# A change to a kernel

A Trainium2 kernel in Tile. Each change is traced through the code before it is run; then its result is given, and at the end why.

## The inputs

From the reference program:

~~~python
D_MODEL = 1024
BATCH = 1
SEQ = 512
DEPTH = 2
CHUNK = 64
D_MIX = D_MODEL
GLA_DV = 96
GLA_DK = 48
GLA_WIDTH = 3 * D_MODEL // 8
GLA_HEADS = GLA_WIDTH // GLA_DV
GLA_KEY_WIDTH = GLA_HEADS * GLA_DK
GLA_GATE_RANK = 16
GLA_GATE_TAU = 16.0
CONV_WIDTH = D_MODEL // 4
CONV_KERNEL = 31
ATT_HEAD_DIM = 64
ATT_WIDTH = 3 * D_MODEL // 8
ATT_HEADS = ATT_WIDTH // ATT_HEAD_DIM
ATT_LEFT_CHUNKS = 8
ATT_BAND_CHUNKS = ATT_LEFT_CHUNKS + 1
ATT_BAND = ATT_BAND_CHUNKS * CHUNK
MAX_REL_DIST = 128
N_REL = 2 * MAX_REL_DIST + 1
D_FF = 4 * D_MODEL
EPS = 1e-6
NEG_INF = -1e30
IN_SIZES = (
    GLA_KEY_WIDTH,
    GLA_KEY_WIDTH,
    GLA_WIDTH,
    GLA_WIDTH,
    GLA_GATE_RANK,
    2 * CONV_WIDTH,
    ATT_WIDTH,
    ATT_WIDTH,
    ATT_WIDTH,
)
D_IN = int(sum(IN_SIZES))
IN_SPLITS = [int(s) for s in np.cumsum(IN_SIZES)[:-1]]
kernel_name = "hybrid_gla_conformer_chunkattn_encoder"
_first_inputs = setup_inputs
_narrow_inputs = setup_inputs
~~~

The reference program's inputs, by name, type and shape:

~~~text
x: float32 [1, 512, 1024]
norm_mix: float32 [2, 1024]
w_in: float32 [2, 1024, 2832]
w_gla_gate: float32 [2, 16, 192]
b_gla_gate: float32 [2, 192]
gla_norm: float32 [2, 384]
w_dw: float32 [2, 31, 256]
b_dw: float32 [2, 256]
conv_ln_g: float32 [2, 256]
conv_ln_b: float32 [2, 256]
rel_bias: float32 [2, 6, 257]
w_out: float32 [2, 1024, 1024]
norm_ffn: float32 [2, 1024]
w_up: float32 [2, 1024, 4096]
w_down: float32 [2, 4096, 1024]
norm_final: float32 [1024]
~~~

## The kernel

This version passes the check below. Parts that the changes do not touch are left out, as marked.

~~~python
# ... lines 1 to 4 stand in the diff
from concourse._compat import with_exitstack
F32 = mybir.dt.float32
F32R = mybir.dt.float32r
AF = mybir.ActivationFunctionType
ALU = mybir.AluOpType
AX = mybir.AxisListType
P = 128
DM = 1024
T = 512
NT = T // P
KT = DM // P
DEPTH = 2
CHUNK = 64
NCH = T // CHUNK
GH, GDK, GDV = 4, 48, 96
GP = 64
GTAU = 16.0
CW, CK = 256, 31
AH, AD = 6, 64
FF = 4 * DM
# ... lines 25 to 34 stand in the diff
def encoder_kernel(
# ... lines 36 to 41 stand in the diff
    wtc: bass.AP,
    cols_d: bass.AP,
    wgate: bass.AP,
    gnorm: bass.AP,
    relx: bass.AP,
    nfin: bass.AP,
    consts: bass.AP,
    out: bass.AP,
):
    nc = tc.nc
    cp = ctx.enter_context(tc.tile_pool(name="cp", bufs=1))
    wp = ctx.enter_context(tc.tile_pool(name="wp", bufs=1))
    sp = ctx.enter_context(tc.tile_pool(name="sp", bufs=1))
    pp = ctx.enter_context(tc.tile_pool(name="pp", bufs=1, space=bass.MemoryType.PSUM))
    def s_tile(name, dt=F32):
        return sp.tile([P, T], dt, tag="s", bufs=50, name=name)
    def small(shape, name):
        return sp.tile(shape, F32, tag="sm", bufs=32, name=name)
    def mm_ps(name):
        return pp.tile([P, T], F32, tag="mm", bufs=3, name=name)
    def aux_ps(name):
        return pp.tile([P, T], F32, tag="aux", bufs=5, name=name)
    hT = [cp.tile([P, T], F32, name=f"hT{k}") for k in range(KT)]
    kc = cp.tile([P, NK], F32, name="kc")
# ... lines 66 to 83 stand in the diff
        return hi, lo
    def split(full, name):
        hi = s_tile(f"{name}h", F32R)
        lo = s_tile(f"{name}l", F32R)
        nc.scalar.copy(out=hi, in_=full)
        nc.vector.tensor_tensor(out=lo, in0=full, in1=hi.bitcast(F32), op=ALU.subtract)
        return hi, lo
    def scaled_split(kt, gcol, name):
        hi = s_tile(f"{name}h", F32R)
        lo = s_tile(f"{name}l", F32R)
        nc.scalar.activation(out=hi, in_=hT[kt], func=AF.Copy, scale=gcol)
        nc.vector.scalar_tensor_tensor(
            out=lo, in0=hT[kt], scalar=gcol, in1=hi.bitcast(F32), op0=ALU.mult, op1=ALU.subtract
        )
        return hi, lo
    def add_square(kt, ss, name):
        if kt == 0:
            nc.scalar.activation(out=ss, in_=hT[kt], func=AF.Square)
        else:
            sq = s_tile(f"{name}sq")
            nc.scalar.activation(out=sq, in_=hT[kt], func=AF.Square)
            nc.gpsimd.tensor_tensor(out=ss, in0=ss, in1=sq, op=ALU.add)
    def group(ps, w, x, kts, first, last, m=P):
        hi, lo = w
        n = len(kts)
        for i, kt in enumerate(kts):
            xh, xl = x[kt]
            sl = slice(i * m, (i + 1) * m)
            nc.tensor.matmul(out=ps, lhsT=hi[:, sl], rhs=xh, start=first and i == 0, stop=False)
            nc.tensor.matmul(out=ps, lhsT=hi[:, sl], rhs=xl, start=False, stop=False)
            nc.tensor.matmul(out=ps, lhsT=lo[:, sl], rhs=xh, start=False, stop=last and i == n - 1)
    def col_sums(src, name, scale, w=ones):
        pc = aux_ps(f"{name}pc")
# ... lines 117 to 126 left out
    def rsqrt(v, n, name):
        y = small([P, n], f"{name}y")
        t = small([P, n], f"{name}t")
        nc.scalar.activation(out=t, in_=v, func=AF.Ln)
        nc.scalar.activation(out=y, in_=t, func=AF.Exp, scale=-0.5)
        r = small([P, n], f"{name}r")
        u = small([P, n], f"{name}u")
        nc.vector.tensor_tensor(out=u, in0=y, in1=y, op=ALU.mult)
        nc.vector.tensor_tensor(out=u, in0=u, in1=v, op=ALU.mult)
        nc.vector.tensor_scalar(out=u, in0=u, scalar1=-0.5, scalar2=1.5, op0=ALU.mult, op1=ALU.add)
        nc.vector.tensor_tensor(out=r, in0=y, in1=u, op=ALU.mult)
        return r
    def bcast(c, name):
        dg = s_tile(f"{name}dg")
        for j in range(NT):
            nc.vector.tensor_scalar(
                out=dg[:, j * P : (j + 1) * P], in0=ident, scalar1=c[:, j : j + 1],
                scalar2=None, op0=ALU.mult,
            )
        pb = aux_ps(f"{name}pb")
        nc.tensor.matmul(out=pb, lhsT=ones, rhs=dg, start=True, stop=True)
        return pb
    def bcast_sb(c, name):
        pb = bcast(c, name)
        rb = s_tile(f"{name}rb")
        nc.scalar.copy(out=rb, in_=pb)
        return rb
    def log_sigmoid(z, n, name):
        t = s_tile(f"{name}t")
        nc.scalar.activation(out=t[:, :n], in_=z, func=AF.Abs)
        nc.scalar.activation(out=t[:, :n], in_=t[:, :n], func=AF.Exp, scale=-1.0)
        nc.scalar.activation(out=t[:, :n], in_=t[:, :n], func=AF.Ln, bias=1.0)
        ls = s_tile(f"{name}ls")
        nc.vector.scalar_tensor_tensor(
            out=ls[:, :n], in0=z, scalar=0.0, in1=t[:, :n], op0=ALU.min, op1=ALU.subtract
        )
        return ls
    def sigmoid(z, n, name):
        ls = log_sigmoid(z, n, name)
        nc.scalar.activation(out=ls[:, :n], in_=ls[:, :n], func=AF.Exp)
        return ls
    class Steps:
        def __init__(self, gen):
            self.gen = gen
        def go(self, n=1):
            for _ in range(n):
                if next(self.gen, None) is None:
                    return
# ... lines 175 to 215 stand in the diff
            b_s = s_tile(f"cb{l}_{c}")
# ... lines 217 to 223 stand in the diff
        mix = [None] * KT
        def conv_steps():
            acc = [s_tile(f"acc{l}_{c}") for c in range(2)]
            for j in range(CK):
                for c in range(2):
                    wj = cl[:, C_DW + c * CK + j : C_DW + c * CK + j + 1]
                    if j == 0:
                        nc.vector.tensor_scalar(
                            out=acc[c], in0=hp[c][:, 0:T], scalar1=wj,
                            scalar2=cl[:, C_BD + c : C_BD + c + 1], op0=ALU.mult, op1=ALU.add,
                        )
                    else:
                        nc.vector.scalar_tensor_tensor(
                            out=acc[c], in0=hp[c][:, j : j + T], scalar=wj, in1=acc[c],
                            op0=ALU.mult, op1=ALU.add,
                        )
                yield True
            sm = s_tile(f"lns{l}")
            nc.gpsimd.tensor_tensor(out=sm, in0=acc[0], in1=acc[1], op=ALU.add)
            pm = aux_ps(f"lnm{l}")
            nc.tensor.matmul(out=pm, lhsT=ones_ln, rhs=sm, start=True, stop=True)
            yield True
            sq = []
            for c in range(2):
                nc.vector.tensor_tensor(out=acc[c], in0=acc[c], in1=pm, op=ALU.subtract)
                q = s_tile(f"lnq{l}_{c}")
                nc.scalar.activation(out=q, in_=acc[c], func=AF.Square)
                sq.append(q)
            nc.gpsimd.tensor_tensor(out=sq[0], in0=sq[0], in1=sq[1], op=ALU.add)
            yield True
            vv = col_sums(sq[0], f"ln{l}", 1.0 / CW)
            rr = rsqrt(vv, NT, f"ln{l}")
            pb = bcast(rr, f"ln{l}")
            yield True
            for c in range(2):
                z = acc[c]
                nc.vector.scalar_tensor_tensor(
                    out=z, in0=z, scalar=cl[:, C_LG + c : C_LG + c + 1], in1=pb,
                    op0=ALU.mult, op1=ALU.mult,
                )
                nc.vector.tensor_scalar(
                    out=z, in0=z, scalar1=cl[:, C_LB + c : C_LB + c + 1], scalar2=None, op0=ALU.add
                )
                s = sigmoid(z, T, f"sw{l}_{c}")
                nc.vector.tensor_tensor(out=s, in0=z, in1=s, op=ALU.mult)
# ... lines 269 to 277 stand in the diff
                parts = (slice(0, GDK), slice(64, P))
            else:
                parts = (slice(0, P),)
            for pr in parts:
# ... lines 282 to 292 stand in the diff
                ps = mm_ps(f"{name}{l}p{t}")
                ts = slice(t * P, (t + 1) * P)
                for kt in range(KT):
                    hi, lo = (a[:, (kt % 2) * n : (kt % 2 + 1) * n] for a in ws[kt // 2])
                    xh, xl = x[kt]
                    nc.tensor.matmul(out=ps[:, :n], lhsT=xh[:, ts], rhs=hi, start=kt == 0, stop=False)
# ... lines 299 to 327 stand in the diff
                pz = aux_ps(f"gz{l}_{i}")
                for j in range(2):
                    t = 2 * i + j
                    nc.tensor.matmul(
                        out=pz[:, j * 256 : (j + 1) * 256], lhsT=qT[0][:, t * P : (t + 1) * P],
                        rhs=wg, start=True, stop=True,
                    )
                a = log_sigmoid(pz, T, f"gl{l}_{i}")
                px = aux_ps(f"gx{l}_{i}")
                nc.tensor.matmul(out=px, lhsT=tri, rhs=a, start=True, stop=True)
                e = s_tile(f"ge{l}_{i}")
                nc.scalar.activation(out=e, in_=px, func=AF.Exp, scale=1.0 / GTAU)
                nc.vector.tensor_tensor(
                    out=e, in0=e, in1=ksp[i].rearrange("p a h d -> p (a h d)"), op=ALU.mult
                )
                kd.append(e)
                ls.append(a)
            pe_ = aux_ps(f"gn{l}")
            for t in range(NT):
                for pr in range(2):
                    o0 = (t % 2) * 256 + pr * P
                    nc.tensor.matmul(
                        out=pe_[:, pr * NCH + 2 * t : pr * NCH + 2 * t + 2],
                        lhsT=ls[t // 2][:, o0 : o0 + P], rhs=ind, start=True, stop=True,
                    )
# ... lines 353 to 523 stand in the diff
        r2b = None
        ssn = s_tile(f"ss1_{l + 1}")
        xn = [None] * KT
# ... lines 527 to 533 stand in the diff
                f = half * (N_UP // 2) + i
                w = w_tile(N_IN + N_OUT + f)
                ps = mm_ps(f"up{l}_{f}")
                group(ps, w, x2, range(KT), True, True)
                if half == 0 and i == 0:
                    v = col_sums(ss, f"n2_{l}", 1.0 / DM)
                    r2 = small([P, NT], f"n2r{l}")
                    nc.vector.reciprocal(out=r2, in_=v)
                    r2b = bcast_sb(r2, f"n2_{l}")
                r = s_tile(f"ur{l}_{f}")
                nc.scalar.activation(out=r, in_=ps, func=AF.Relu)
                nc.scalar.activation(out=r, in_=r, func=AF.Square)
                hi = s_tile(f"uh{l}_{f}", F32R)
                lo = s_tile(f"ul{l}_{f}", F32R)
                nc.vector.tensor_copy(out=hi, in_=r)
                nc.vector.tensor_tensor(out=lo, in0=r, in1=hi.bitcast(F32), op=ALU.subtract)
                hh.append((hi, lo))
            for m in range(KT):
                ps = mm_ps(f"dn{l}_{half}_{m}")
                for q in range(2):
                    w = w_tile(N_IN + N_OUT + N_UP + m * 4 + half * 2 + q)
                    group(ps, w, hh[q * KT : (q + 1) * KT], range(KT), q == 0, q == 1)
                t = s_tile(f"dt{l}_{half}_{m}")
                nc.vector.tensor_tensor(out=t, in0=ps, in1=r2b, op=ALU.mult)
                nc.vector.tensor_tensor(out=hT[m], in0=hT[m], in1=t, op=ALU.add)
                if half == 1:
                    add_square(m, ssn, f"s1{l + 1}_{m}")
                    if not last:
                        xn[m] = scaled_split(m, cln[:, m : m + 1], f"x{l + 1}_{m}")
        x, ss = xn, ssn
    v = col_sums(ss, "nf", 1.0 / DM)
    rc = rsqrt(v, NT, "nf")
    pb = bcast(rc, "nf")
    for m in range(KT):
        o = s_tile(f"of{m}")
        nc.vector.scalar_tensor_tensor(
            out=o, in0=hT[m], scalar=nf[:, m : m + 1], in1=pb, op0=ALU.mult, op1=ALU.mult
        )
        nc.sync.dma_start(out=out[m], in_=o)
def _layout(a):
    import numpy as np
    f = np.float32
    def arr(n):
        return np.asarray(a[n])
    def tall(w):
        return w.reshape(-1, P, w.shape[1]).transpose(1, 0, 2).reshape(P, -1)
    def pad_heads(w):
        o = np.zeros(w.shape[:-1] + (GH, GP), f)
        o[..., :GDK] = w.reshape(w.shape[:-1] + (GH, GDK))
        return o.reshape(w.shape[:-1] + (GH * GP,))
# ... lines 584 to 589 stand in the diff
    cols = np.empty((DEPTH, P, NCOL), f)
    wgate = np.zeros((DEPTH, P, GH * GP), f)
    wgl, bgl = arr("w_gla_gate"), arr("b_gla_gate")
    for l in range(DEPTH):
        w = w_in[l]
# ... lines 595 to 605 stand in the diff
        ]
        for i, t in enumerate(tiles):
# ... lines 608 to 616 stand in the diff
            arr("w_dw")[l].reshape(CK, 2, P).transpose(2, 1, 0).reshape(P, 2 * CK)
        )
        for c, n in ((C_BD, "b_dw"), (C_LG, "conv_ln_g"), (C_LB, "conv_ln_b")):
            cols[l, :, c : c + 2] = arr(n)[l].reshape(2, P).T
        wgate[l, 112:128] = pad_heads(wgl[l])
        wgate[l, GDK] = pad_heads(bgl[l])
    dist = np.arange(P)[:, None] + (T - P) - np.arange(T)[None, :]
    relx = arr("rel_bias")[:, :, np.clip(dist, -MAXREL, MAXREL) + MAXREL]
    i = np.arange(P)
    consts = np.zeros((P, NK), f)
    consts[:, K_ID : K_ID + P] = i[:, None] == i[None, :]
    consts[:, K_TRI : K_TRI + P] = (i[:, None] > i[None, :]) & (
        i[:, None] // CHUNK == i[None, :] // CHUNK
    )
    consts[:, K_IND : K_IND + 2] = i[:, None] // CHUNK == np.arange(2)[None, :]
# ... lines 632 to 637 stand in the diff
        "wtc": wtc,
        "cols": cols,
        "wgate": wgate,
        "gnorm": arr("gla_norm"),
        "relx": np.ascontiguousarray(relx),
        "nfin": np.ascontiguousarray(arr("norm_final").reshape(8, P).T),
        "consts": consts,
    }
def kernel(**inputs):
    import numpy as np
    import concourse.bacc as bacc
    from concourse.bass_utils import run_bass_kernel_spmd
    nc = bacc.Bacc("TRN2", target_bir_lowering=False, num_devices=1)
    arrays, args = {}, []
    for name, a in _layout(inputs).items():
        a = np.ascontiguousarray(a)
        arrays[f"in_{name}"] = a
        args.append(
            nc.dram_tensor(f"in_{name}", a.shape, mybir.dt.from_np(a.dtype), kind="ExternalInput").ap()
        )
    o = nc.dram_tensor("out_y", (KT, P, T), F32, kind="ExternalOutput").ap()
    with tile.TileContext(nc) as tc:
        encoder_kernel(tc, *args, o)
    r = run_bass_kernel_spmd(nc, [arrays], core_ids=[0])
    y = np.asarray(r.results[0]["out_y"]).reshape(DM, T)
    return np.ascontiguousarray(y.T)[None]
~~~

## The check

Each version is built for the chip and then run in the instruction-level simulator with its race detector on. The run must end, and the outputs must be finite and agree with the reference within bounds. A version can fail by a data race, a semaphore race, a deadlock, NaN or inf, wrong values, a read of memory that it has not written, or a refusal by the build. The simulator fills memory that was never written with NaN and refuses most reads of bytes that still belong to an earlier tile. Tile gives a tile its slot at its first write; tiles of one tag take their slots in the order in which the code first writes them, while other ready work may be reordered; a deadlock over slots is found when the kernel is built. The race detector takes semaphore waits and drains, with what follows from them, as order. Queue order serves between TensorE's matmuls and transposes, except in the row-tile case below; on another engine it does not order a compute instruction's write after an earlier compute instruction's read, whatever the distance. It also counts as data races, when nothing orders them, two engines on one PSUM bank and 32-partition quadrant, reads included; two matmuls from different row tiles of one tiling mode into one bank and quadrant; and two Pool instructions in which different Q7 cores both read or both write the same 16 partitions, the cores being counted from each operand's start partition. A wait on an engine's compute instruction covers its earlier compute instructions. Most reads of SBUF or PSUM bytes last written under another tensor's name are refused, padding included.

## Change 1, to the kernel above

~~~diff
--- before.py
+++ after.py
@@ -1,4 +1,4 @@
-from contextlib import ExitStack
+from contextlib import ExitStack, nullcontext
 import concourse.bass as bass
 import concourse.tile as tile
 from concourse import mybir
@@ -25,10 +25,11 @@
 EPS = 1e-6
 NEG = -1e30
 MAXREL = 128
-N_IN, N_OUT, N_UP = 12, 8, 32
+N_IN, N_OUT, N_UP, NWO = 9, 2, 32, 6
 CHA = 192 + 288
 CHB = 96 + 384
 CHC = 384
+NC3 = 3 * P
 C_NM, C_NF, C_DW, C_BD, C_LG, C_LB, NCOL = 0, 8, 16, 78, 80, 82, 84
 K_ID, K_TRI, K_IND, K_QS, NK = 0, 128, 256, 258, 259
 @with_exitstack
@@ -36,6 +37,8 @@
     ctx: ExitStack,
     tc: tile.TileContext,
     xT: bass.AP,
+    wc: bass.AP,
+    wo: bass.AP,
     wm: bass.AP,
     wta: bass.AP,
     wtb: bass.AP,
@@ -66,18 +69,18 @@
     ones = cp.tile([P, P], F32, name="ones")
     ones_ln = cp.tile([P, P], F32, name="ones_ln")
     nf = cp.tile([P, KT], F32, name="nf")
-    st = [cp.tile([P, 2, 192], F32, name=f"st{i}") for i in range(2)]
     ksp = [cp.tile([P, 2, GH, GP], F32, name=f"ksp{i}") for i in range(2)]
     hp = [cp.tile([P, CK - 1 + T], F32, name=f"hp{i}") for i in range(2)]
     ident = kc[:, K_ID : K_ID + P]
     tri = kc[:, K_TRI : K_TRI + P]
     ind = kc[:, K_IND : K_IND + 2]
     qsc = kc[:, K_QS : K_QS + 1]
+    ahead = [False]
     def prep(src, n, name):
         raw = wp.tile([P, n], F32, tag="wraw", bufs=4, name=f"r_{name}")
         hi = wp.tile([P, n], F32R, tag="whi", bufs=5, name=f"h_{name}")
         lo = wp.tile([P, n], F32R, tag="wlo", bufs=5, name=f"l_{name}")
-        with tc.high_priority():
+        with tc.high_priority() if ahead[0] else nullcontext():
             nc.sync.dma_start(out=raw, in_=src)
             nc.scalar.copy(out=hi, in_=raw)
             nc.vector.tensor_tensor(out=lo, in0=raw, in1=hi.bitcast(F32), op=ALU.subtract)
@@ -175,41 +178,53 @@
         def finish(self):
             for _ in self.gen:
                 pass
-    for k in range(KT):
-        nc.scalar.dma_start(out=hT[k], in_=xT[k])
-        if k == 0:
-            nc.scalar.dma_start(out=kc, in_=consts)
-    nc.scalar.dma_start(out=nf, in_=nfin)
+    nc.scalar.preload_act_table_set("natural_log_exp_and_others")
     nc.vector.memset(ones, 1.0)
     nc.vector.memset(ones_ln, 1.0 / CW)
     for i in range(2):
-        nc.gpsimd.memset(st[i], 0.0)
         nc.gpsimd.memset(ksp[i], 0.0)
         nc.gpsimd.memset(hp[i][:, 0 : CK - 1], 0.0)
     x = [None] * KT
     ss = None
     for l in range(DEPTH):
         cl = cp.tile([P, NCOL], F32, name=f"cl{l}")
-        nc.scalar.dma_start(out=cl, in_=cols_d[l])
+        nc.sync.dma_start(out=cl, in_=cols_d[l])
         wg = cp.tile([P, GH * GP], F32, name=f"wg{l}")
-        nc.scalar.dma_start(out=wg, in_=wgate[l])
         gn = cp.tile([P, GH * GDV], F32, name=f"gn{l}")
-        nc.scalar.dma_start(out=gn, in_=gnorm[l : l + 1, :].broadcast_to([P, GH * GDV]))
         if l == 0:
             ss = s_tile("ss0")
-            for k in range(KT):
-                x[k] = scaled_split(k, cl[:, C_NM + k : C_NM + k + 1], f"x0_{k}")
-                add_square(k, ss, f"s0_{k}")
         def w_tile(i):
             return prep(wm[l, i], KT * P, f"w{l}_{i}")
-        def in_group(i):
+        def in_group(i, alloc=mm_ps):
             w = w_tile(i)
-            ps = mm_ps(f"in{l}_{i}")
+            ps = alloc(f"in{l}_{i}")
             group(ps, w, x, range(KT), True, True)
             return ps
-        psb = [in_group(0), in_group(1)]
+        psb = [mm_ps(f"cv{l}_{c}") for c in range(3)]
+        k = 0
+        for n in (1, 1, 2, 2, 2):
+            if l == 0:
+                for i in range(n):
+                    nc.sync.dma_start(out=hT[k + i], in_=xT[k + i])
+            w = prep(wc[l, :, k * NC3 : (k + n) * NC3], n * NC3, f"wc{l}_{k}")
+            for i in range(n):
+                kt = k + i
+                if l == 0:
+                    x[kt] = scaled_split(kt, cl[:, C_NM + kt : C_NM + kt + 1], f"x0_{kt}")
+                    add_square(kt, ss, f"s0_{kt}")
+                for c in range(3):
+                    wk = tuple(a[:, i * NC3 + c * P : i * NC3 + (c + 1) * P] for a in w)
+                    group(psb[c], wk, x[kt : kt + 1], [0], kt == 0, kt == KT - 1)
+            k += n
+        if l == 0:
+            nc.sync.dma_start(out=kc, in_=consts)
+            nc.sync.dma_start(out=nf, in_=nfin)
+        nc.sync.dma_start(out=wg, in_=wgate[l])
+        nc.sync.dma_start(out=gn, in_=gnorm[l : l + 1, :].broadcast_to([P, GH * GDV]))
         v = col_sums(ss, f"n1_{l}", 1.0 / DM)
         rc = rsqrt(v, NT, f"n1_{l}")
+        psb.append(in_group(0, aux_ps))
+        ahead[0] = True
         rb = bcast_sb(rc, f"n1_{l}")
         sg = []
         for c in range(2):
@@ -217,7 +232,7 @@
             nc.vector.tensor_tensor(out=b_s, in0=psb[c], in1=rb, op=ALU.mult)
             sg.append(sigmoid(b_s, T, f"cs{l}_{c}"))
         for c in range(2):
-            psa = in_group(2 + c)
+            psa = psb[2 + c]
             a_s = s_tile(f"ca{l}_{c}")
             nc.vector.tensor_tensor(out=a_s, in0=psa, in1=rb, op=ALU.mult)
             nc.vector.tensor_tensor(out=hp[c][:, CK - 1 :], in0=a_s, in1=sg[c], op=ALU.mult)
@@ -269,9 +284,14 @@
                 mix[3 + c] = split(s, f"mc{l}_{c}")
                 yield True
         conv = Steps(conv_steps())
-        qT = []
-        for i in range(2):
-            ps = in_group(4 + i)
+        g_s = [s_tile(f"gg{l}_{t}") for t in range(NT)]
+        v_s = [s_tile(f"gv{l}_{t}") for t in range(NT)]
+        av = [s_tile(f"av{l}_{t}") for t in range(NT)]
+        gates = [None] * NT
+        qT = [None, None]
+        gmx = [sp.tile([P, 3, T], F32R, tag=f"gmx{i}", name=f"gmx{l}_{i}") for i in range(2)]
+        def gla_query(i):
+            ps = in_group(1 + i)
             q = s_tile(f"gq{l}_{i}")
             if i == 0:
                 nc.gpsimd.memset(q[32:64], 1.0)
@@ -282,11 +302,7 @@
                 nc.vector.scalar_tensor_tensor(
                     out=q[pr], in0=ps[pr], scalar=qsc[pr], in1=rb[pr], op0=ALU.mult, op1=ALU.mult
                 )
-            qT.append(q)
-            conv.go(2)
-        g_s = [s_tile(f"gg{l}_{t}") for t in range(NT)]
-        v_s = [s_tile(f"gv{l}_{t}") for t in range(NT)]
-        av = [s_tile(f"av{l}_{t}") for t in range(NT)]
+            qT[i] = q
         def token_group(wt, n, name, evac):
             ws = [prep(wt[l, i], 2 * n, f"{name}{l}_{i}") for i in range(4)]
             for t in range(NT):
@@ -299,29 +315,22 @@
                     nc.tensor.matmul(out=ps[:, :n], lhsT=xh[:, ts], rhs=lo, start=False, stop=False)
                     nc.tensor.matmul(out=ps[:, :n], lhsT=xl[:, ts], rhs=hi, start=False, stop=kt == KT - 1)
                 evac(t, ps)
-                conv.go(2)
+                yield True
+        def scaled(out, in_, t):
+            nc.scalar.activation(out=out, in_=in_, func=AF.Copy, scale=rc[:, t : t + 1])
         def evac_a(t, ps):
-            nc.scalar.activation(
-                out=ksp[t // 2][:, t % 2, :, 0:GDK],
-                in_=ps[:, 0:192].rearrange("p (h d) -> p h d", d=GDK),
-                func=AF.Copy, scale=rc[:, t : t + 1],
+            scaled(
+                ksp[t // 2][:, t % 2, :, 0:GDK], ps[:, 0:192].rearrange("p (h d) -> p h d", d=GDK), t
             )
-            nc.scalar.activation(
-                out=g_s[t][:, 0:288], in_=ps[:, 192:480], func=AF.Copy, scale=rc[:, t : t + 1]
-            )
+            scaled(v_s[t][:, 0:288], ps[:, 192:480], t)
         def evac_b(t, ps):
-            nc.scalar.activation(
-                out=g_s[t][:, 288:384], in_=ps[:, 0:96], func=AF.Copy, scale=rc[:, t : t + 1]
-            )
-            nc.scalar.activation(
-                out=v_s[t][:, 0:384], in_=ps[:, 96:480], func=AF.Copy, scale=rc[:, t : t + 1]
-            )
+            scaled(v_s[t][:, 288:384], ps[:, 0:96], t)
+            scaled(av[t][:, 0:384], ps[:, 96:480], t)
         def evac_c(t, ps):
-            nc.scalar.activation(
-                out=av[t][:, 0:384], in_=ps[:, 0:384], func=AF.Copy, scale=rc[:, t : t + 1]
-            )
-        token_group(wta, CHA, "ta", evac_a)
-        gmx = [sp.tile([P, 3, T], F32R, tag=f"gmx{i}", name=f"gmx{l}_{i}") for i in range(2)]
+            scaled(g_s[t][:, 0:384], ps[:, 0:384], t)
+            s = sigmoid(g_s[t][:, 0:384], 384, f"gs{l}_{t}")
+            nc.gpsimd.tensor_tensor(out=s[:, 0:384], in0=s[:, 0:384], in1=g_s[t][:, 0:384], op=ALU.mult)
+            gates[t] = s
         def gla_gates():
             kd, ls = [], []
             for i in range(2):
@@ -353,171 +362,212 @@
             dec = small([P, 2 * NCH], f"dec{l}")
             nc.scalar.activation(out=dec, in_=pe_[:, 0 : 2 * NCH], func=AF.Exp, scale=1.0 / GTAU)
             return kd, dec
-        kd, dec = gla_gates()
-        token_group(wtb, CHB, "tb", evac_b)
-        def gla_steps():
-            gates = []
+        def gla_states(kd, dec, o_s):
+            prev = None
             for t in range(NT):
-                s = sigmoid(g_s[t][:, 0:384], 384, f"gs{l}_{t}")
-                nc.gpsimd.tensor_tensor(
-                    out=g_s[t][:, 0:384], in0=g_s[t][:, 0:384], in1=gn, op=ALU.mult
-                )
-                nc.vector.tensor_tensor(
-                    out=s[:, 0:384], in0=s[:, 0:384], in1=g_s[t][:, 0:384], op=ALU.mult
-                )
-                gates.append(s)
-                yield True
-            po = None
-            for n in range(NCH):
-                t, h = n // 2, n % 2
-                rows = slice(h * CHUNK, (h + 1) * CHUNK)
-                pk = aux_ps(f"kv{l}_{n}")
-                for pr in range(2):
-                    o0 = (t % 2) * 256 + pr * P
-                    nc.tensor.matmul(
-                        out=pk[:, pr * 192 : (pr + 1) * 192],
-                        lhsT=kd[t // 2][rows, o0 : o0 + P],
-                        rhs=v_s[t][rows, pr * 192 : (pr + 1) * 192], start=True, stop=True,
-                    )
-                cur, prev = st[n % 2], st[(n + 1) % 2]
-                for pr in range(2):
-                    for hh in range(2):
-                        rr = slice(hh * GP, (hh + 1) * GP)
-                        cc = slice(hh * GDV, (hh + 1) * GDV)
-                        src = pk[rr, pr * 192 + hh * GDV : pr * 192 + (hh + 1) * GDV]
-                        if n == 0:
-                            nc.vector.tensor_copy(out=cur[rr, pr, cc], in_=src)
-                        else:
+                sts = []
+                for h in range(2):
+                    n = 2 * t + h
+                    rows = slice(h * CHUNK, (h + 1) * CHUNK)
+                    pk = aux_ps(f"kv{l}_{n}")
+                    for pr in range(2):
+                        for hh in range(2):
+                            hd = 2 * pr + hh
+                            o0 = (t % 2) * 256 + hd * GP
+                            nc.tensor.matmul(
+                                out=pk[hh * GP : (hh + 1) * GP, pr * GDV : (pr + 1) * GDV],
+                                lhsT=kd[t // 2][rows, o0 : o0 + GP],
+                                rhs=v_s[t][rows, hd * GDV : (hd + 1) * GDV], start=True, stop=True,
+                            )
+                    cur = sp.tile([P, 2 * GDV], F32, tag="st", bufs=4, name=f"st{l}_{n}")
+                    if n == 0:
+                        nc.vector.tensor_copy(out=cur, in_=pk[:, 0 : 2 * GDV])
+                    else:
+                        for pr in range(2):
+                            cc = slice(pr * GDV, (pr + 1) * GDV)
                             nc.vector.scalar_tensor_tensor(
-                                out=cur[rr, pr, cc], in0=prev[rr, pr, cc],
-                                scalar=dec[rr, pr * NCH + n : pr * NCH + n + 1], in1=src,
+                                out=cur[:, cc], in0=prev[:, cc],
+                                scalar=dec[:, pr * NCH + n : pr * NCH + n + 1], in1=pk[:, cc],
                                 op0=ALU.mult, op1=ALU.add,
                             )
-                if h == 0:
-                    po = aux_ps(f"go{l}_{t}")
-                for pr in range(2):
-                    nc.tensor.matmul(
-                        out=po[rows, pr * 192 : (pr + 1) * 192],
-                        lhsT=qT[pr][:, n * CHUNK : (n + 1) * CHUNK], rhs=cur[:, pr, :],
-                        start=True, stop=True,
+                    prev = cur
+                    sts.append(cur)
+                    yield True
+                po = aux_ps(f"go{l}_{t}")
+                for hd in range(GH):
+                    pr, hh = hd // 2, hd % 2
+                    rr = slice(hh * GP, (hh + 1) * GP)
+                    for h in range(2):
+                        n = 2 * t + h
+                        nc.tensor.matmul(
+                            out=po[h * CHUNK : (h + 1) * CHUNK, hd * GDV : (hd + 1) * GDV],
+                            lhsT=qT[pr][rr, n * CHUNK : (n + 1) * CHUNK],
+                            rhs=sts[h][rr, pr * GDV : (pr + 1) * GDV], start=True, stop=True,
+                        )
+                o = s_tile(f"os{l}_{t}")
+                nc.scalar.copy(out=o[:, 0:384], in_=po[:, 0:384])
+                o_s.append(o)
+                yield True
+                sq = s_tile(f"oq{l}_{t}")
+                nc.scalar.activation(out=sq[:, 0:384], in_=o[:, 0:384], func=AF.Square)
+                vs = small([P, GH], f"ov{l}_{t}")
+                nc.vector.reduce_sum(
+                    out=vs, in_=sq[:, 0:384].rearrange("p (h d) -> p h d", d=GDV), axis=AX.X
+                )
+                nc.vector.tensor_scalar(
+                    out=vs, in0=vs, scalar1=1.0 / GDV, scalar2=EPS, op0=ALU.mult, op1=ALU.add
+                )
+                r = rsqrt(vs, GH, f"on{l}_{t}")
+                for g in range(GH):
+                    gc = slice(g * GDV, (g + 1) * GDV)
+                    nc.vector.scalar_tensor_tensor(
+                        out=o[:, gc], in0=o[:, gc], scalar=r[:, g : g + 1], in1=gn[:, gc],
+                        op0=ALU.mult, op1=ALU.mult,
                     )
                 yield True
-                if h == 1:
-                    o_s = s_tile(f"os{l}_{t}")
-                    nc.scalar.copy(out=o_s[:, 0:384], in_=po[:, 0:384])
-                    sq = s_tile(f"oq{l}_{t}")
-                    nc.scalar.activation(out=sq[:, 0:384], in_=o_s[:, 0:384], func=AF.Square)
-                    vs = small([P, GH], f"ov{l}_{t}")
-                    nc.vector.reduce_sum(
-                        out=vs, in_=sq[:, 0:384].rearrange("p (h d) -> p h d", d=GDV), axis=AX.X
-                    )
-                    nc.vector.tensor_scalar(
-                        out=vs, in0=vs, scalar1=1.0 / GDV, scalar2=EPS, op0=ALU.mult, op1=ALU.add
-                    )
-                    r = rsqrt(vs, GH, f"on{l}_{t}")
-                    for g in range(GH):
-                        gc = slice(g * GDV, (g + 1) * GDV)
-                        nc.vector.scalar_tensor_tensor(
-                            out=o_s[:, gc], in0=o_s[:, gc], scalar=r[:, g : g + 1],
-                            in1=gates[t][:, gc], op0=ALU.mult, op1=ALU.mult,
-                        )
-                    yield True
-                    pt = aux_ps(f"ot{l}_{t}")
-                    for f in range(3):
-                        nc.tensor.transpose(
-                            out=pt[:, f * P : (f + 1) * P], in_=o_s[:, f * P : (f + 1) * P],
-                            identity=ident,
-                        )
-                    src = pt[:, 0:384].rearrange("p (f q) -> p f q", q=P)
-                    ts = slice(t * P, (t + 1) * P)
-                    nc.scalar.copy(out=gmx[0][:, :, ts], in_=src)
-                    nc.vector.tensor_tensor(
-                        out=gmx[1][:, :, ts], in0=src, in1=gmx[0].bitcast(F32)[:, :, ts],
-                        op=ALU.subtract,
-                    )
-                    yield True
-        gla = Steps(gla_steps())
-        token_group(wtc, CHC, "tc", lambda t, ps: (evac_c(t, ps), gla.go(2)))
+        def gla_out(o_s, t):
+            o = o_s[t]
+            nc.vector.tensor_tensor(
+                out=o[:, 0:384], in0=o[:, 0:384], in1=gates[t][:, 0:384], op=ALU.mult
+            )
+            pt = aux_ps(f"ot{l}_{t}")
+            for f in range(3):
+                nc.tensor.transpose(
+                    out=pt[:, f * P : (f + 1) * P], in_=o[:, f * P : (f + 1) * P], identity=ident
+                )
+            src = pt[:, 0:384].rearrange("p (f q) -> p f q", q=P)
+            ts = slice(t * P, (t + 1) * P)
+            nc.scalar.copy(out=gmx[0][:, :, ts], in_=src)
+            nc.vector.tensor_tensor(
+                out=gmx[1][:, :, ts], in0=src, in1=gmx[0].bitcast(F32)[:, :, ts], op=ALU.subtract
+            )
         bias = []
         for h in range(AH):
             b = s_tile(f"ab{l}_{h}")
-            nc.scalar.dma_start(out=b, in_=relx[l, h])
+            nc.sync.dma_start(out=b, in_=relx[l, h])
             nc.gpsimd.memset(b[0:CHUNK, T - CHUNK : T], NEG)
             bias.append(b)
-        for pr in range(AH // 2):
+        def att_qk(pr):
             qk = []
             for i in range(2):
-                ps = in_group(6 + 2 * pr + i)
+                ps = in_group(3 + 2 * pr + i, aux_ps if pr == 0 else mm_ps)
                 s = s_tile(f"aq{l}_{pr}_{i}")
                 nc.vector.scalar_tensor_tensor(
                     out=s, in0=ps, scalar=AD ** -0.5 if i == 0 else 1.0, in1=rb,
                     op0=ALU.mult, op1=ALU.mult,
                 )
                 qk.append(s)
-                conv.go(3)
-                gla.go(2)
+                yield qk
+        def att_pair(pr, qk):
             q_, k_ = qk
             po = aux_ps(f"ao{l}_{pr}")
-            for i in range(NT):
+            units = [(i, s) for i in range(NT) for s in range(2)]
+            probs, pts = {}, {}
+            def softmax(i, s):
                 n = (i + 1) * P
-                pts = []
-                for s in range(2):
-                    h = 2 * pr + s
-                    nm_ = f"{l}_{h}_{i}"
-                    rows = slice(s * AD, (s + 1) * AD)
-                    psc = aux_ps(f"sc{nm_}")
-                    nc.tensor.matmul(
-                        out=psc[:, 0:n], lhsT=q_[rows, i * P : (i + 1) * P], rhs=k_[rows, 0:n],
-                        start=True, stop=True,
+                nm_ = f"{l}_{2 * pr + s}_{i}"
+                rows = slice(s * AD, (s + 1) * AD)
+                psc = aux_ps(f"sc{nm_}")
+                nc.tensor.matmul(
+                    out=psc[:, 0:n], lhsT=q_[rows, i * P : (i + 1) * P], rhs=k_[rows, 0:n],
+                    start=True, stop=True,
+                )
+                sn = s_tile(f"sn{nm_}")
+                mx = small([P, 1], f"mx{nm_}")
+                nc.vector.tensor_tensor_reduce(
+                    out=sn[:, 0:n], in0=psc[:, 0:n], in1=bias[2 * pr + s][:, T - n : T], scale=-1.0,
+                    scalar=3.0e38, op0=ALU.add, op1=ALU.min, accum_out=mx,
+                )
+                sm = small([P, 1], f"su{nm_}")
+                nc.scalar.activation(
+                    out=sn[:, 0:n], in_=sn[:, 0:n], func=AF.Exp, scale=-1.0, bias=mx, accum_out=sm
+                )
+                ri = small([P, 1], f"ri{nm_}")
+                nc.vector.reciprocal(out=ri, in_=sm)
+                nc.scalar.activation(out=sn[:, 0:n], in_=sn[:, 0:n], func=AF.Copy, scale=ri)
+                probs[i, s] = sn
+            def turn(i, s):
+                n = (i + 1) * P
+                nm_ = f"{l}_{2 * pr + s}_{i}"
+                sn = probs[i, s]
+                pt = aux_ps(f"pt{nm_}")
+                for j in range(i + 1):
+                    nc.tensor.transpose(
+                        out=pt[:, j * P : (j + 1) * P], in_=sn[:, j * P : (j + 1) * P], identity=ident
                     )
-                    sn = s_tile(f"sn{nm_}")
-                    mx = small([P, 1], f"mx{nm_}")
-                    nc.vector.tensor_tensor_reduce(
-                        out=sn[:, 0:n], in0=psc[:, 0:n], in1=bias[h][:, T - n : T], scale=-1.0,
-                        scalar=3.0e38, op0=ALU.add, op1=ALU.min, accum_out=mx,
-                    )
-                    sm = small([P, 1], f"su{nm_}")
-                    nc.scalar.activation(
-                        out=sn[:, 0:n], in_=sn[:, 0:n], func=AF.Exp, scale=-1.0, bias=mx, accum_out=sm
-                    )
-                    ri = small([P, 1], f"ri{nm_}")
-                    nc.vector.reciprocal(out=ri, in_=sm)
-                    nc.vector.tensor_scalar(
-                        out=sn[:, 0:n], in0=sn[:, 0:n], scalar1=ri, scalar2=None, op0=ALU.mult
-                    )
-                    pt = aux_ps(f"pt{nm_}")
-                    for j in range(i + 1):
-                        nc.tensor.transpose(
-                            out=pt[:, j * P : (j + 1) * P], in_=sn[:, j * P : (j + 1) * P], identity=ident
-                        )
-                    pts_ = s_tile(f"ps{nm_}")
-                    nc.scalar.copy(out=pts_[:, 0:n], in_=pt[:, 0:n])
-                    pts.append(pts_)
+                p_ = s_tile(f"ps{nm_}")
+                nc.scalar.copy(out=p_[:, 0:n], in_=pt[:, 0:n])
+                pts[i, s] = p_
+            def values(i):
                 for j in range(i + 1):
                     for s in range(2):
                         h = 2 * pr + s
                         nc.tensor.matmul(
                             out=po[s * AD : (s + 1) * AD, i * P : (i + 1) * P],
                             lhsT=av[j][:, h * AD : (h + 1) * AD],
-                            rhs=pts[s][:, j * P : (j + 1) * P],
+                            rhs=pts[i, s][:, j * P : (j + 1) * P],
                             start=j == 0, stop=j == i,
                         )
-                conv.go(1)
-                gla.go(1)
+            ahead = 3
+            for idx in range(len(units) + ahead + 1):
+                if idx < len(units):
+                    softmax(*units[idx])
+                if 0 <= idx - ahead < len(units):
+                    turn(*units[idx - ahead])
+                done = idx - ahead - 1
+                if done >= 0 and done % 2 == 1:
+                    values(units[done][0])
+                yield True
             mix[5 + pr] = split(po, f"ma{l}_{pr}")
+        def run(*gens, side=()):
+            for g in gens:
+                for r in g:
+                    for s, n in side:
+                        s.go(n)
+        qk = [None] * 3
+        def qk_into(pr):
+            for r in att_qk(pr):
+                qk[pr] = r
+                yield True
+        def gla_queries():
+            for i in range(2):
+                gla_query(i)
+                yield True
+        run(qk_into(0), token_group(wtb, CHB, "tb", evac_b), side=[(conv, 2)])
+        att = Steps(att_pair(0, qk[0]))
+        run(qk_into(1), gla_queries(), side=[(att, 3), (conv, 2)])
+        att.finish()
+        att = Steps(att_pair(1, qk[1]))
+        run(token_group(wta, CHA, "ta", evac_a), side=[(att, 3), (conv, 2)])
+        att.finish()
+        kd, dec = gla_gates()
+        o_s = []
+        gla = Steps(gla_states(kd, dec, o_s))
+        run(qk_into(2), side=[(gla, 3), (conv, 2)])
+        att = Steps(att_pair(2, qk[2]))
+        run(token_group(wtc, CHC, "tc", evac_c), side=[(att, 3), (gla, 3), (conv, 2)])
         gla.finish()
+        att.finish()
         conv.finish()
+        for t in range(NT):
+            gla_out(o_s, t)
         for f in range(3):
             mix[f] = (gmx[0][:, f, :], gmx[1][:, f, :])
         x2 = [None] * KT
         ss = s_tile(f"ss2_{l}")
-        order = [3, 4, 5, 6, 0, 1, 2, 7]
+        order = [5, 6, 3, 4, 7, 0, 1, 2]
+        wide = [mm_ps(f"op{l}_{m}") if m < 3 else aux_ps(f"op{l}_{m}") for m in range(NWO)]
+        for i, kt in enumerate(order):
+            w = prep(wo[l, kt], NWO * P, f"wo{l}_{kt}")
+            for m in range(NWO):
+                wk = tuple(a[:, m * P : (m + 1) * P] for a in w)
+                group(wide[m], wk, mix[kt : kt + 1], [0], i == 0, i == KT - 1)
         for m in range(KT):
-            w = w_tile(N_IN + m)
-            ps = mm_ps(f"op{l}_{m}")
-            for i, kt in enumerate(order):
-                wk = tuple(a[:, kt * P : (kt + 1) * P] for a in w)
-                group(ps, wk, mix, [kt], i == 0, i == KT - 1)
+            if m < NWO:
+                ps = wide[m]
+            else:
+                ps = mm_ps(f"op{l}_{m}")
+                group(ps, w_tile(N_IN + m - NWO), mix, range(KT), True, True)
             nc.vector.tensor_tensor(out=hT[m], in0=hT[m], in1=ps, op=ALU.add)
             x2[m] = scaled_split(m, cl[:, C_NF + m : C_NF + m + 1], f"x2{l}_{m}")
             add_square(m, ss, f"s2{l}_{m}")
@@ -527,7 +577,7 @@
         last = l == DEPTH - 1
         if not last:
             cln = cp.tile([P, KT], F32, name=f"cln{l}")
-            nc.scalar.dma_start(out=cln, in_=cols_d[l + 1, :, C_NM : C_NM + KT])
+            nc.sync.dma_start(out=cln, in_=cols_d[l + 1, :, C_NM : C_NM + KT])
         for half in range(2):
             hh = []
             for i in range(N_UP // 2):
@@ -584,6 +634,8 @@
     w_in, w_out, w_up, w_down = arr("w_in"), arr("w_out"), arr("w_up"), arr("w_down")
     gq, gk, gv, gg, glr, cu, aq, ak, av = 0, 192, 384, 768, 1152, 1168, 1680, 2064, 2448
     wm = np.empty((DEPTH, N_IN + N_OUT + 2 * N_UP, P, KT * P), f)
+    wo = np.empty((DEPTH, KT, P, NWO * P), f)
+    wc = np.empty((DEPTH, P, KT * NC3), f)
     wta = np.empty((DEPTH, 4, P, 2 * CHA), f)
     wtb = np.empty((DEPTH, 4, P, 2 * CHB), f)
     wtc = np.empty((DEPTH, 4, P, 2 * CHC), f)
@@ -595,11 +647,13 @@
         qp = pad_heads(w[:, gq : gq + 192])
         qa = qp[:, 0:P].copy()
         qa[:, 112:128] = w[:, glr : glr + 16]
-        tiles = [w[:, cu + o : cu + o + P] for o in (256, 384, 0, 128)]
-        tiles += [qa, qp[:, P : 2 * P]]
+        c3 = np.concatenate([w[:, cu + o : cu + o + P] for o in (256, 384, 0)], axis=1)
+        wc[l] = c3.reshape(KT, P, NC3).transpose(1, 0, 2).reshape(P, KT * NC3)
+        tiles = [w[:, cu + P : cu + 2 * P], qa, qp[:, P : 2 * P]]
         for p in range(AH // 2):
             tiles += [w[:, aq + p * P : aq + (p + 1) * P], w[:, ak + p * P : ak + (p + 1) * P]]
-        tiles += [w_out[l][:, m * P : (m + 1) * P] for m in range(KT)]
+        tiles += [w_out[l][:, m * P : (m + 1) * P] for m in range(NWO, KT)]
+        wo[l] = w_out[l].reshape(KT, P, DM)[:, :, : NWO * P]
         tiles += [w_up[l][:, m * P : (m + 1) * P] for m in range(N_UP)]
         tiles += [
             w_down[l][q * DM : (q + 1) * DM, m * P : (m + 1) * P] for m in range(KT) for q in range(4)
@@ -608,9 +662,9 @@
             wm[l, i] = tall(t)
         def wide(c):
             return c.reshape(4, 2, P, c.shape[1]).transpose(0, 2, 1, 3).reshape(4, P, -1)
-        wta[l] = wide(np.concatenate([w[:, gk : gk + 192], w[:, gg : gg + 288]], axis=1))
-        wtb[l] = wide(np.concatenate([w[:, gg + 288 : gg + 384], w[:, gv : gv + 384]], axis=1))
-        wtc[l] = wide(w[:, av : av + 384])
+        wta[l] = wide(np.concatenate([w[:, gk : gk + 192], w[:, gv : gv + 288]], axis=1))
+        wtb[l] = wide(np.concatenate([w[:, gv + 288 : gv + 384], w[:, av : av + 384]], axis=1))
+        wtc[l] = wide(w[:, gg : gg + 384])
         cols[l, :, C_NM : C_NM + 8] = arr("norm_mix")[l].reshape(8, P).T
         cols[l, :, C_NF : C_NF + 8] = arr("norm_ffn")[l].reshape(8, P).T
         cols[l, :, C_DW : C_DW + 62] = (
@@ -632,6 +686,8 @@
     consts[:, K_QS] = np.where(i < 112, GDK ** -0.5, 1.0)
     return {
         "xT": np.ascontiguousarray(arr("x")[0].T).reshape(KT, P, T),
+        "wc": wc,
+        "wo": wo,
         "wm": wm,
         "wta": wta,
         "wtb": wtb,
~~~

### Trace

1. The hunks in order.
- The import adds `nullcontext`.
- The constants become `N_IN, N_OUT, NWO = 9, 2, 6` and `NC3 = 384`, with new inputs `wc` and `wo`.
- The persistent `st` tiles go, and `prep` takes high priority only once `ahead[0]` is set.
- The prologue moves its DMAs to `nc.sync`, preloads a table set, and accumulates three `mm` banks `psb` per k-tile. A fourth `psb` comes from `aux`.
- `psa = psb[2 + c]` replaces `in_group(2 + c)`.
- `gla_query`, `token_group` and the evacuations are rearranged over `g_s`, `v_s`, `av`, `gates` and `ksp`.
- `gla_states` uses 64-wide matmuls into `pk` and `po` (`aux`) and a new SBUF tag `st` with `bufs=4`.
- Attention is pipelined as `softmax`, `turn` and `values` over `aux` banks, under a new interleaving order.
- The output projection holds six `wide` banks, three `mm` and three `aux`.
- The `cln` DMA moves to sync, and `_layout` builds `wc` and `wo` and regroups `wta`, `wtb` and `wtc`.

2. Weight indices. `tiles` now holds 3 + 6 = 9 input tiles, 2 output tiles, 32 up and 32 down, which equals `N_IN + N_OUT + 2 * N_UP` = 75. `in_group(0)` is `cu + 128`, the second value half. `1 + i` gives the GLA queries, and `3 + 2 * pr + i` runs from 3 to 8. `N_IN + m - NWO` gives 9 and 10 for m = 6 and 7, and the up tiles start at 11. These agree with `_layout`.

3. Prologue. With n = 1, 1, 2, 2, 2, k runs 0, 1, 2, 4, 6 and ends at 8. `wk` is 128 columns at `i * 384 + c * 128`, at most 768, below the 1024 of `w_tile`. The three groups sit in three separate banks, so each `start` clears only its own bits. `c3` orders the columns 256, 384, 0, so `psb[0]` and `psb[1]` are the gates and `psb[2]` is value half 0. `kc` is loaded before the first printed use of `ident` in `bcast`. Most of the body of `col_sums` is left out.

4. Can the prologue deadlock on slots? The three `mm` tiles stay live until `rb` exists. `rb` needs only `aux` tiles: `pc`, `psb[3]` and `pb`, which is 3 of 5. No `mm` tile is asked for before `rb`, so no cycle forms here.

5. Token groups. `wta` is gk (192) plus gv 0:288, and `evac_a` writes `v_s[t][:, 0:288]`. `wtb` is gv 288:384 plus av, and `evac_b` writes `v_s[t][:, 288:384]` and `av[t][:, 0:384]`. The order is tb, then ta, then `gla_states`, so `v_s` columns 0:384 are all written before the read at `hd * 96`, whose top is 384. `av` is written before `att_pair(0, ...)` is created.

6. `pk` matmuls in `gla_states`. For chunk n, `rows` is 0:64 for h = 0 and 64:128 for h = 1. All four matmuls into one `pk` use the same `rows`, and each chunk takes its own `pk = aux_ps(f"kv{l}_{n}")`. One bank therefore sees one row tile, and hh picks the column tile at partitions 0:64 or 64:128. Partitions 0:128 and columns 0:192 are all written, which covers `pk[:, 0 : 2 * GDV]`. Each matmul has `start=True, stop=True`, so nothing accumulates. Pad columns 48:64 of `kd` are `e` times the zeros of `nc.gpsimd.memset(ksp[i], 0.0)`.

7. Tag `st`. At t = 1, chunk 2 reads `prev` (chunk 1) and writes a third slot, and chunk 3 takes the fourth. Chunk 4 needs chunk 0's slot, whose last reader is a `po` matmul of t = 0, traced earlier. Four slots suffice, and `prev` is written under its own name before each read.

8. `po` matmuls in `gla_states`. Do two row tiles write one bank and quadrant? `po = aux_ps(f"go{l}_{t}")` is one `[P, 512]` fp32 tile, 2 KiB per partition, a single bank. The operands are `lhsT=qT[pr][rr, ...]` and `rhs=sts[h][rr, ...]`, with `rr = slice(hh * GP, (hh + 1) * GP)`. The loop at t = 0 gives:
- hd 0, h 0: rows 0:64, output partitions 0:64, columns 0:96.
- hd 0, h 1: rows 0:64, output partitions 64:128, columns 0:96.
- hd 1, h 0: rows 64:128, output partitions 0:64, columns 96:192.
- hd 1, h 1: rows 64:128, output partitions 64:128, columns 96:192.
- hd 2 and hd 3 repeat the pattern at columns 192:288 and 288:384.

The Trainium skill, "TensorE: Matmul & The Clock Gate", states that the row tile comes from the operands' start partition. So hd 0 uses row tile 0 and hd 1 uses row tile 64, both in the 64 by 64 mode. The first and third matmuls both write quadrants 0 and 1 of `po`'s bank from different row tiles.

9. Is anything between them an order? No other engine's instruction on `po` lies between the eight matmuls, and `nc.scalar.copy(out=o[:, 0:384], ...)` comes after all of them. They carry TensorE queue order only, which the check does not accept across row tiles. A semaphore wait on `qT` or `sts` waits for VectorE work and says nothing of the first matmul's completion. The Trainium skill, "PSUM — Partial Sum Buffer", states that different row tiles cannot use one bank at the same time, that software must synchronize them, and that two such writes into one bank and quadrant raise the collision. The removed code used `lhsT=qT[pr][:, ...]` over all 128 rows, which had a single row tile. The conflict is new and arises at every t of both layers.

10. Attention banks. `softmax` alternates rows 0:64 and 64:128, but each unit takes its own `psc` tile. `values` contracts over 128 rows. Its groups s = 0 and s = 1 write partitions 0:64 and 64:128, different quadrants, so one `start=j == 0` leaves the other group's bits alone. `values` fires at idx 5, 7, 9 and 11, after `turn` of units 1, 3, 5 and 7 at idx 4, 6, 8 and 10.

11. `aux` slots. `ao` holds one slot for a whole pair. The `sc`, `pt`, `kv` and `go` tiles are each read out by the next traced instructions. The conv `pm` and `pb` each live across one yield or two. That leaves at most about three held of five.

12. Output projection. `wide` takes 3 `mm` and 3 `aux` tiles. The m = 6 tile waits for `wide[0]`, which the add into `hT[0]` frees without needing m = 6. `mix[5]` to `mix[7]`, `mix[3]`, `mix[4]` and `gmx` are complete before the loop.

13. Tag `s`, 50 slots. At the third `token_group` of a layer the long-lived tiles are `x` 16, `rb`, `bias` 6, `av` 4, `v_s` 4, `acc` 2, `qT` 2, `kd` 2, `mix[5]` and `mix[6]` 4, and `qk[2]` 2, which is 43. On top come `gates`, `o_s`, up to four `sn`, three `ps`, then `mix[3]` and `mix[4]`, and transients, while `kd`, `v_s` and finished tiles free as the steps advance. The peak is close to 50 and a slot deadlock at build is possible, though the printed lines do not make it certain. The Trainium skill does not say anything of `preload_act_table_set`.

14. Weighing. The row-tile conflict of steps 8 and 9 is present on every schedule and is first met at t = 0 of layer 0. The `s` slot pressure would be found earlier, at build, but it is only possible. The indices and layouts traced give the right values. The forecast is a data race, a PSUM bank conflict among the `po` matmuls of `gla_states`.

Verdict before the run: it fails with a data race (chance of passing: 9 in 100).

### Result

The version failed with a data race.

~~~text
PsumBankConflict: PSUM bank conflict (core 0): PE WRITE(go0_0_1286) and the earlier PE WRITE(go0_0_1286) both use PSUM bank 3, partitions 0-31, and nothing orders them: the earlier instruction is PE instruction #587 and engine PE is only synchronized with PE instructions through #582. PSUM collision: two Tensor Engine matmuls from different row tiles (stationary operands at SBUF partitions 0 and 64, tiling mode 64x64) write the same PSUM bank quadrant (partitions 0-63 and 0-63) without ordering. The PE array runs different row tiles of one tiling mode concurrently; on trn2 this is NRT error 1004 (PSUM_COLLISION) at 4 or more fp32 columns per matmul and silently wrong sums at 1-2 columns.
Prior Instruction I-1287 :  PE Matmult wait:S[DVE_49]>=162 out=[dt.float32@go0_0_1286_set:[[512, 64], [1, 96]]] in=[dt.float32@st0_0_1276_set:[[192, 64], [1, 96]], dt.float32@gq0_0_784_set:[[512, 64], [1, 64]]] start_tensor_calc=True stop_tensor_calc=True tile_size=(64, 64) tile_position=(0, 0) 
Current Instruction I-1289 :  PE Matmult out=[dt.float32@go0_0_1286_set+96:[[512, 64], [1, 96]]] in=[dt.float32@st0_0_1276_set+12288:[[192, 64], [1, 96]], dt.float32@gq0_0_784_set+32768:[[512, 64], [1, 64]]] start_tensor_calc=True stop_tensor_calc=True tile_size=(64, 64) tile_position=(64, 0) 
~~~

## Trying a fix

Steps 8 and 9 found this fault. PE #587 and the later I-1289 are `hd` 0 and `hd` 1 at `h` 0, reading row tiles 0 and 64 and writing `go0_0`, bank 3. A repair can give each `hh` its own bank; the other matmuls of 64 rows, into `pk` and `psc`, already use one row tile per bank.

~~~diff
--- before.py
+++ after.py
@@ -394,5 +394,5 @@
                     sts.append(cur)
                     yield True
-                po = aux_ps(f"go{l}_{t}")
+                po = [aux_ps(f"go{l}_{t}_{hh}") for hh in range(2)]
                 for hd in range(GH):
                     pr, hh = hd // 2, hd % 2
@@ -401,10 +401,12 @@
                         n = 2 * t + h
                         nc.tensor.matmul(
-                            out=po[h * CHUNK : (h + 1) * CHUNK, hd * GDV : (hd + 1) * GDV],
+                            out=po[hh][h * CHUNK : (h + 1) * CHUNK, hd * GDV : (hd + 1) * GDV],
                             lhsT=qT[pr][rr, n * CHUNK : (n + 1) * CHUNK],
                             rhs=sts[h][rr, pr * GDV : (pr + 1) * GDV], start=True, stop=True,
                         )
                 o = s_tile(f"os{l}_{t}")
-                nc.scalar.copy(out=o[:, 0:384], in_=po[:, 0:384])
+                for hd in range(GH):
+                    gc = slice(hd * GDV, (hd + 1) * GDV)
+                    nc.scalar.copy(out=o[:, gc], in_=po[hd % 2][:, gc])
                 o_s.append(o)
                 yield True
~~~

Each output bank now sees one row tile, and the four copies read exactly the 96 columns that each head wrote, on all 128 partitions, so `o[:, 0:384]` is complete. One more `aux` slot is needed: `ao`, one tile of the convolution and the two `go` tiles make 4 of 5, all `go` tiles being read before the step yields. No `s` tile is added. A later fault that the first one hid is the main remaining risk. Chance of passing: 85 in 100.

The patched version passed the check.

The pass confirms that one bank per `hh` removes the conflict and that the second `go` slot raises no slot deadlock; it was not run on a chip. The patch cures the fault and keeps the 64-row matmuls on their two row tiles. It gives up one more `aux` slot at each `t`, and one copy becomes four. The printed code shows no other place to mend.

## Why change 1 failed

The deciding rule stands in the message and in the Trainium skill, "PSUM — Partial Sum Buffer": different row tiles of one tiling mode may not write one bank and quadrant unordered, even in disjoint columns. Before the change `qT[pr][:, ...]` was contracted over all 128 rows, which left one row tile per bank.

A chip would be harmed too: at 96 fp32 columns, above the limit of 4, overlapping writes raise error 1004.

The trace in hindsight. The forecast was right, and steps 8 and 9 decided it. One numbered step is false, step 13 in its list of live tiles, and the verdict did not rest on it.

Step 13's items do add up to 43, but not all are live at the third `token_group`: the last reader of `rb` is in `att_qk(2)`, and those of `bias[0]` to `bias[3]` are in the finished pairs 0 and 1. At most 38 of the 43 remain, so its pressure is overstated. Its doubt over tag `s` is settled: the version was built and reached the simulator, so no slot deadlock arose. The same settles the slot questions of steps 4, 7, 11 and 12, and that the build accepts `preload_act_table_set`.

Steps 3 and 4 rested on the partly left-out `col_sums`. Step 11's "about three held of five" was an estimate, not a count. The values and layouts traced in steps 2, 5 and 10 were run to the end in the patched version, whose outputs agree with the reference; the trace named no second fault, and none showed.

To carry over. When a change splits a contraction into row slices that start at different partitions, such as 64 rows at 0 and at 64, list for each PSUM tile the start partition of `lhsT` and `rhs` and the output quadrants of every matmul into it. Two row tiles of one tiling mode may not write one bank and quadrant unless a wait or an explicit drain orders them, whatever their columns; separate PSUM tiles, as here, avoid the conflict.
